# Placing the forget-gate low-part step among the Vector engine's top-k bisection passes

A Trainium2 kernel in raw Bass, reviewed for correctness before it was run.

## The reference

~~~python
import jax, jax.numpy as jnp
from jax import lax
import numpy as np
D_MODEL = 1024
BATCH = 1
SEQ = 1024
DEPTH = 1
D_HEAD = 64
N_HEADS_TOTAL = D_MODEL // D_HEAD
D_MIX = N_HEADS_TOTAL * D_HEAD
N_HEADS_DSA = N_HEADS_TOTAL // 2
N_HEADS_FOX = N_HEADS_TOTAL - N_HEADS_DSA
N_IDX_HEADS = 4
D_IDX = 64
TOP_K_MAX = 256
ROPE_THETA = 500000.0
ROT_DIM = D_HEAD // 4
ROT_DIM_IDX = D_IDX // 4
D_FF = ((8 * D_MODEL // 3 + 255) // 256) * 256
BLOCK_Q_FOX = 128
BLOCK_Q_DSA = 64
N_MOD = 6
RMS_EPS = 1e-6
SPLIT_SIZES = (
    N_HEADS_DSA * D_HEAD,
    N_HEADS_DSA * D_HEAD,
    N_HEADS_DSA * D_HEAD,
    N_IDX_HEADS * D_IDX,
    D_IDX,
    N_IDX_HEADS,
    N_HEADS_FOX * D_HEAD,
    N_HEADS_FOX * D_HEAD,
    N_HEADS_FOX * D_HEAD,
    N_HEADS_FOX,
)
D_IN = int(sum(SPLIT_SIZES))
SPLIT_POINTS = [int(v) for v in np.cumsum(SPLIT_SIZES)[:-1]]
kernel_name = "hymba_dsa_fox_adaln_block"
def rms_norm(x, g):
    xf = x.astype(jnp.float32)
    y = xf * lax.rsqrt(jnp.mean(xf * xf, axis=-1, keepdims=True) + RMS_EPS)
    return (y * g.astype(jnp.float32)).astype(x.dtype)
def modulate(h, shift, scale):
    return h * (1 + scale[:, None, :]) + shift[:, None, :]
def split_heads(a, n):
    return a.reshape(a.shape[0], a.shape[1], n, -1)
def rope_partial(x, positions, rot_dim):
    half = rot_dim // 2
    inv_freq = ROPE_THETA ** (-jnp.arange(0, rot_dim, 2, dtype=jnp.float32) / rot_dim)
    ang = positions.astype(jnp.float32)[..., None] * inv_freq
    cos = jnp.cos(ang)[:, :, None, :]
    sin = jnp.sin(ang)[:, :, None, :]
    xf = x.astype(jnp.float32)
    x1, x2, rest = xf[..., :half], xf[..., half:rot_dim], xf[..., rot_dim:]
    out = jnp.concatenate([x1 * cos - x2 * sin, x2 * cos + x1 * sin, rest], axis=-1)
    return out.astype(x.dtype)
def to_blocks(a, bq):
    b, s = a.shape[0], a.shape[1]
    return a.reshape(b, s // bq, bq, *a.shape[2:]).swapaxes(0, 1)
def from_blocks(a):
    a = a.swapaxes(0, 1)
    return a.reshape(a.shape[0], a.shape[1] * a.shape[2], *a.shape[3:])
def dsa_attention(q, k, v, iq, ik, iw, k_top):
    s_len = q.shape[1]
    scale = D_HEAD ** -0.5
    idx_scale = D_IDX ** -0.5
    key_pos = jnp.arange(s_len)
    ik32 = ik.astype(jnp.float32)
    def one_block(args):
        qb, iqb, iwb, qpos = args
        dots = jnp.einsum('bqhd,bsd->bqhs', iqb.astype(jnp.float32), ik32) * idx_scale
        score = jnp.einsum('bqhs,bqh->bqs', jax.nn.relu(dots), iwb.astype(jnp.float32))
        causal = key_pos[None, :] <= qpos[:, None]
        score = jnp.where(causal[None], score, -jnp.inf)
        _, idx = lax.top_k(score, k_top)
        valid = idx <= qpos[None, :, None]
        k_sel = jax.vmap(lambda kk, ii: kk[ii])(k, idx)
        v_sel = jax.vmap(lambda vv, ii: vv[ii])(v, idx)
        logits = jnp.einsum('bqhd,bqkhd->bhqk', qb, k_sel).astype(jnp.float32) * scale
        logits = jnp.where(valid[:, None], logits, -jnp.inf)
        p = jax.nn.softmax(logits, axis=-1).astype(v.dtype)
        return jnp.einsum('bhqk,bqkhd->bqhd', p, v_sel)
    qpos = jnp.arange(s_len).reshape(s_len // BLOCK_Q_DSA, BLOCK_Q_DSA)
    out = lax.map(one_block, (to_blocks(q, BLOCK_Q_DSA), to_blocks(iq, BLOCK_Q_DSA),
                              to_blocks(iw, BLOCK_Q_DSA), qpos))
    return from_blocks(out)
def fox_attention(q, k, v, log_f):
    s_len = q.shape[1]
    scale = D_HEAD ** -0.5
    cum = jnp.cumsum(log_f, axis=1)
    cum_keys = cum.transpose(0, 2, 1)
    key_pos = jnp.arange(s_len)
    def one_block(args):
        qb, cq, qpos = args
        logits = jnp.einsum('bqhd,bshd->bhqs', qb, k).astype(jnp.float32) * scale
        bias = cq.transpose(0, 2, 1)[..., :, None] - cum_keys[..., None, :]
        causal = key_pos[None, :] <= qpos[:, None]
        logits = jnp.where(causal[None, None], logits + bias, -jnp.inf)
        p = jax.nn.softmax(logits, axis=-1).astype(v.dtype)
        return jnp.einsum('bhqs,bshd->bqhd', p, v)
    qpos = jnp.arange(s_len).reshape(s_len // BLOCK_Q_FOX, BLOCK_Q_FOX)
    out = lax.map(one_block, (to_blocks(q, BLOCK_Q_FOX), to_blocks(cum, BLOCK_Q_FOX), qpos))
    return from_blocks(out)
def hybrid_mixer(h, positions, w_in, b_forget, dsa_norm_g, fox_norm_g, w_out, k_top):
    b, s, _ = h.shape
    proj = h @ w_in
    q_d, k_d, v_d, iq, ik, iw, q_f, k_f, v_f, f_logit = jnp.split(proj, SPLIT_POINTS, axis=-1)
    q_d = rope_partial(split_heads(q_d, N_HEADS_DSA), positions, ROT_DIM)
    k_d = rope_partial(split_heads(k_d, N_HEADS_DSA), positions, ROT_DIM)
    v_d = split_heads(v_d, N_HEADS_DSA)
    iq = rope_partial(split_heads(iq, N_IDX_HEADS), positions, ROT_DIM_IDX)
    ik = rope_partial(ik[:, :, None, :], positions, ROT_DIM_IDX)[:, :, 0, :]
    iw = iw * (N_IDX_HEADS ** -0.5)
    o_d = dsa_attention(q_d, k_d, v_d, iq, ik, iw, k_top).reshape(b, s, -1)
    log_f = jax.nn.log_sigmoid((f_logit + b_forget).astype(jnp.float32))
    o_f = fox_attention(split_heads(q_f, N_HEADS_FOX), split_heads(k_f, N_HEADS_FOX),
                        split_heads(v_f, N_HEADS_FOX), log_f).reshape(b, s, -1)
    y = jnp.concatenate([rms_norm(o_d, dsa_norm_g), rms_norm(o_f, fox_norm_g)], axis=-1)
    return y @ w_out
def swiglu(h, w_gate, w_up, w_down):
    return (jax.nn.silu(h @ w_gate) * (h @ w_up)) @ w_down
def setup_inputs(seed: int = 0) -> dict:
    key = jax.random.key(seed)
    ks = jax.random.split(key, 16)
    f32 = jnp.float32
    nrm = lambda k, shape, s: jax.random.normal(k, shape, f32) * s
    x = jax.random.normal(ks[0], (BATCH, SEQ, D_MODEL), f32)
    c = jax.random.normal(ks[1], (BATCH, D_MODEL), f32)
    offset = jax.random.randint(ks[2], (BATCH, 1), 0, 1024, dtype=jnp.int32)
    positions = (offset + jnp.arange(SEQ, dtype=jnp.int32)[None, :]).astype(jnp.int32)
    return {
        "x": x,
        "c": c,
        "positions": positions,
        "ada_w": nrm(ks[3], (DEPTH, D_MODEL, N_MOD * D_MODEL), 0.5 * D_MODEL ** -0.5),
        "ada_b": nrm(ks[4], (DEPTH, N_MOD * D_MODEL), 0.02),
        "norm_attn_g": 1.0 + nrm(ks[5], (DEPTH, D_MODEL), 0.02),
        "w_in": nrm(ks[6], (DEPTH, D_MODEL, D_IN), D_MODEL ** -0.5),
        "b_forget": 2.0 + nrm(ks[7], (DEPTH, N_HEADS_FOX), 0.5),
        "dsa_norm_g": 1.0 + nrm(ks[8], (DEPTH, N_HEADS_DSA * D_HEAD), 0.02),
        "fox_norm_g": 1.0 + nrm(ks[9], (DEPTH, N_HEADS_FOX * D_HEAD), 0.02),
        "w_out": nrm(ks[10], (DEPTH, D_MIX, D_MODEL), D_MIX ** -0.5),
        "norm_ffn_g": 1.0 + nrm(ks[11], (DEPTH, D_MODEL), 0.02),
        "w_gate": nrm(ks[12], (DEPTH, D_MODEL, D_FF), D_MODEL ** -0.5),
        "w_up": nrm(ks[13], (DEPTH, D_MODEL, D_FF), D_MODEL ** -0.5),
        "w_down": nrm(ks[14], (DEPTH, D_FF, D_MODEL), D_FF ** -0.5),
        "final_norm_g": 1.0 + nrm(ks[15], (D_MODEL,), 0.02),
    }
def reference(x, c, positions, ada_w, ada_b, norm_attn_g, w_in, b_forget, dsa_norm_g,
              fox_norm_g, w_out, norm_ffn_g, w_gate, w_up, w_down, final_norm_g):
    s_len = x.shape[1]
    k_top = min(TOP_K_MAX, s_len // 4)
    c_act = jax.nn.silu(c)
    for l in range(DEPTH):
        mod = c_act @ ada_w[l] + ada_b[l]
        sh1, sc1, g1, sh2, sc2, g2 = jnp.split(mod, N_MOD, axis=-1)
        h = modulate(rms_norm(x, norm_attn_g[l]), sh1, sc1)
        x = x + g1[:, None, :] * hybrid_mixer(h, positions, w_in[l], b_forget[l], dsa_norm_g[l],
                                              fox_norm_g[l], w_out[l], k_top)
        h = modulate(rms_norm(x, norm_ffn_g[l]), sh2, sc2)
        x = x + g2[:, None, :] * swiglu(h, w_gate[l], w_up[l], w_down[l])
    return rms_norm(x, final_norm_g)
_drawn_inputs = setup_inputs
def setup_inputs(seed=0):
    import zlib
    import numpy as np
    out = dict(_drawn_inputs(seed))
    spreads = {}
    factors = {'norm_attn_g': 4.594,
     'dsa_norm_g': 8.0,
     'fox_norm_g': 8.0,
     'norm_ffn_g': 8.0,
     'final_norm_g': 2.867}
    for name, (base, spread) in spreads.items():
        noise = np.random.default_rng([zlib.crc32(name.encode()), seed]).standard_normal(out[name].shape)
        drawn = base * np.exp(spread * noise) if base else spread * noise
        out[name] = __import__('jax').numpy.asarray(drawn.astype(out[name].dtype))
    for name, factor in factors.items():
        out[name] = (out[name] * factor).astype(out[name].dtype)
    return out
~~~

## The kernel before

This version deadlocked:

~~~text
DeadlockException: Deadlock detected!
simulate(): machine quiescent with 43 timeline(s) still parked — deadlock:
  core 0 I-1163: parked on SemWait { wait: SyncWait { sync_type: semaphore, id: 170, ant_name: Some("cumT_ok"), wait_mode: sem_ge_imm, wait_value: Some(2), wait_reg: None }, receive_overhead_ns: 4 }
  core 0 I-145: parked on SemWait { wait: SyncWait { sync_type: semaphore, id: 149, ant_name: Some("pj_ev"), wait_mode: sem_ge_imm, wait_value: Some(23), wait_reg: None }, receive_overhead_ns: 0 }
  core 0 I-3045: parked on SemWait { wait: SyncWait { sync_type: semaphore, id: 163, ant_name: Some("sign_cnt"), wait_mode: sem_ge_imm, wait_value: Some(6), wait_reg: None }, receive_overhead_ns: 7 }
  core 0 I-3047: parked on DeviceAcquire { device: Engine { engine: DVE, component: WAIT_STAGE }, role: OTHER, parts: DeviceParts { mask: 65535, mode: 0 } }
  core 0 I-3049: parked on DeviceAcquire { device: Engine { engine: DVE, component: WAIT_STAGE }, role: OTHER, parts: DeviceParts { mask: 65535, mode: 0 } }
  core 0 I-3051: parked on DeviceAcquire { device: Engine { engine: DVE, component: WAIT_STAGE }, role: OTHER, parts: DeviceParts { mask: 65535, mode: 0 } }
  core 0 I-568: parked on SemWait { wait: SyncWait { sync_type: semaphore, id: 113, ant_name: Some("raw_in0"), wait_mode: sem_ge_imm, wait_value: Some(176), wait_reg: None }, receive_overhead_ns: 8 }
[cut]
~~~

Parts that the change does not touch are left out, as marked.

~~~python
from contextlib import ExitStack
import numpy as np
import concourse.bass as bass
from concourse import mybir
F32 = mybir.dt.float32
F32R = mybir.dt.float32r
I32 = mybir.dt.int32
ALU = mybir.AluOpType
ACT = mybir.ActivationFunctionType
P = 128
SEQ = 1024
D = 1024
TT = SEQ // P
KT = D // P
DH = 64
NH = 8
IH = 4
ROT = DH // 4
HALF = ROT // 2
TOPK = min(256, SEQ // 4)
THETA = 500000.0
EPS = 1e-6
DFF = 2816
FT = DFF // P
FI = FT // 2
BANK = 512
GW = NH * DH
IDXW = IH * DH + DH + IH + NH
COL_IDX = 3 * GW
COL_FOX = COL_IDX + IH * DH + DH + IH
COL_F = COL_FOX + 3 * GW
BIG = 1e30
TINY = 2.0 ** -126
EXPONENTS = [64, 64, 64, 32, 16, 8, 4, 2, 1]
MANTISSA = 23
SIGN_TILES = (6, 7)
BISECT = len(EXPONENTS) + MANTISSA
FORGET_STEP = 2
SOFT = DH ** -0.5
CHUNK_COL = [COL_IDX, COL_FOX, COL_FOX + GW, COL_FOX + 2 * GW, 0, GW, 2 * GW]
NC = len(CHUNK_COL)
PIECES = 4
N_PROJ = NC * PIECES
N_OUT = KT
N_FFN0 = N_PROJ + N_OUT
FIRST_TOPK = TOPK // P
UNITS = 2 * NH * TT
def sel_off(t):
    return P * t * (t + 1) // 2
def proj_order():
# ... lines 51 to 57 left out
    while step < BISECT:
        here = between.setdefault(divmod(at, TT), [])
        for _ in range(1 + (at % 3 == 0)):
            if step < BISECT:
                here.append(("count", step))
                step += 1
                if step == FORGET_STEP:
                    here.append(("forget",))
        at += 1
# ... lines 67 to 75 left out
PROJ_ORDER = proj_order()
RMAGIC = 1.5 * 2.0 ** 23
PI_IN = 3.1415925
INV_FREQ = np.float32(THETA) ** (-np.arange(0, ROT, 2, dtype=np.float32) / ROT)
TWO_PI_A = 6.28125
TWO_PI_B = float(np.float32(round((2 * np.pi - 6.28125) * 2 ** 20) / 2 ** 20))
TWO_PI_C = float(2 * np.pi - 6.28125 - round((2 * np.pi - 6.28125) * 2 ** 20) / 2 ** 20)
ROPE_STEPS = 19
CHOICE_LATE = {t: 2 for t in range(TT)}
MOD_FIRST = 4
MOD_TILES = (1, 3, 5, 7)
MOD_PER_HEAD = len(MOD_TILES)
MOD_HEADS = MOD_FIRST - (-4 * KT // MOD_PER_HEAD)
WO_HEAD = [13, 13, 14, 14, 14, 14, 14, 14]
Y_GROUPS = [(k, half) for ks in (range(KT // 2, KT), range(KT // 2)) for half in range(2) for k in ks]
CHOICE_EARLY = 12
MOD_UNITS = [13 * TT + 5, 13 * TT + 6, 13 * TT + 7, 14 * TT + 5, 14 * TT + 6]
# ... lines 93 to 105 left out
def build(nc, x, c, positions, ada_w, ada_b, norm_attn_g, w_in, b_forget, dsa_norm_g, fox_norm_g,
# ... lines 107 to 110 left out
    qkv = nc.dram_tensor("qkv_scratch", (NC - 1, SEQ, GW), F32, kind="Internal").ap()
    cum_dram = nc.dram_tensor("cum_scratch", (2, NH, SEQ), F32, kind="Internal").ap()
# ... lines 113 to 115 left out
    with ExitStack() as ctx:
        def sem(name):
            return ctx.enter_context(nc.semaphore(name))
        def alloc(stack, name, shape, dt=F32):
            return stack.enter_context(nc.sbuf_tensor(name, shape, dt))
# ... lines 121 to 168 left out
        O = at(0, "O", [P, TT, D])
        g1b = at(32, "g1b", [P, D])
        g2b = at(36, "g2b", [P, D])
        QT = at(40, "QT", [P, 2, SEQ], F32R)
        KA = at(48, "KA", [P, 2, SEQ], F32R)
        KB = at(56, "KB", [P, 2, SEQ], F32R)
        LP = at(64, "LP", [P, 3, SEQ])
        PT = at(76, "PT", [P, 2, SEQ])
# ... lines 177 to 180 left out
        CQ = at(104, "CQ", [P, 2, SEQ], F32R)
        CK = at(112, "CK", [P, 2, SEQ], F32R)
# ... lines 183 to 207 left out
        PS = ctx.enter_context(nc.psum_tensor("PS", [P, 8, BANK], F32))
# ... lines 209 to 321 left out
        SMALL = 16 * 7
        GROUPS = 2 * NH // 4
# ... lines 324 to 787 left out
        def _(dve):
# ... lines 789 to 832 left out
                    dve.wait_ge(nt_hi, g + 1)
                    dve.tensor_tensor(hl[:, k, cols], hf1[:, g % 2, :], hh[:, k, cols].bitcast(F32),
                                      ALU.subtract).then_inc(nt_lo, 1)
            x_over_rms(0)
            dve.wait_ge(mod1_pe, 1)
            dve.tensor_copy(shiftB[:, 0, :], PS[:, 2, 0:KT]).then_inc(mod1_ok, 1)
            dve.scalar_tensor_tensor(out=scaleA[:, 0, :], in0=PS[:, 2, KT:2 * KT], scalar=1.0, in1=gains[:, 0, :],
                                     op0=ALU.add, op1=ALU.mult).then_inc(mod1_ok, 1)
            first_lo(0)
            x_over_rms(1)
            first_lo(1)
            dve.wait_ge(pj_ev, TT)
            dve.wait_ge(rope_sin, 2)
            v4 = idxn[:, :, 0:(IH + 1) * DH].rearrange("p t (h d) -> p t h d", d=DH)
            x1, x2 = v4[:, :, :, 0:HALF], v4[:, :, :, HALF:ROT]
            co = cosT[:].unsqueeze(2).to_broadcast([P, TT, IH + 1, HALF])
            si = sinT[:].unsqueeze(2).to_broadcast([P, TT, IH + 1, HALF])
            tm = [rot[:, i, :].rearrange("p (t h d) -> p t h d", t=TT, h=IH + 1) for i in range(4)]
            for dst, a, b in ((tm[0], x1, co), (tm[1], x2, si), (tm[2], x2, co), (tm[3], x1, si)):
                dve.tensor_tensor(dst, a, b, ALU.mult).then_inc(ir_st, 1)
            dve.wait_ge(ir_st, 4)
            dve.tensor_tensor(x1, tm[0], tm[1], ALU.subtract).then_inc(ir_st, 1)
            dve.tensor_tensor(x2, tm[2], tm[3], ALU.add).then_inc(ir_st, 1)
            dve.tensor_scalar(iws[:], idxn[:, :, (IH + 1) * DH:(IH + 1) * DH + IH], IH ** -0.5, None,
                              ALU.mult).then_inc(ir_st, 1)
            dve.wait_ge(ir_st, 7)
            def index_item(m):
                if m >= 2:
                    dve.wait_ge(ix_pe, 2 * (m - 1))
                if m == 0:
                    k = idxn[:, :, IH * DH:(IH + 1) * DH]
                    dve.tensor_copy(ixs[:, 0], k.unsqueeze(2).to_broadcast([P, TT, 2, DH])).then_inc(ix_ready, 1)
                    return
                q = idxn[:, :, (m - 1) * DH:m * DH]
                dve.tensor_copy(ixs[:, m % 2, :, 0, :].bitcast(F32R), q).then_inc(ix_hi, 1)
                dve.wait_ge(ix_hi, m)
                dve.tensor_tensor(ixs[:, m % 2, :, 1, :], q, ixs[:, m % 2, :, 0, :], ALU.subtract).then_inc(ix_ready, 1)
            index_item(0)
            index_item(1)
            for half in range(2):
                cols = slice(half * BANK, (half + 1) * BANK)
                dve.wait_ge(ix_ev, half + 1)
                dve.tensor_tensor(kbi[:, cols], PS[:, 4 + half, :], kai[:, cols].bitcast(F32), ALU.subtract).then_inc(ix_kb, 1)
            for m in range(2, IH + 1):
                index_item(m)
            fht = [fg[:, i, :].rearrange("p (h t) -> p h t", h=NH) for i in range(4)]
            dve.tensor_tensor(fht[0], idxn[:, :, IDXW - NH:IDXW].rearrange("p t h -> p h t"),
                              bfor[:].unsqueeze(2).to_broadcast([P, NH, TT]), ALU.add).then_inc(fg_v, 1)
            dve.wait_ge(fg_v, 1)
            dve.tensor_scalar(fg[:, 2, :], fg[:, 0, :], 0.0, None, ALU.min).then_inc(fg_v, 1)
            dve.scalar_tensor_tensor(out=fg[:, 1, :], in0=fg[:, 0, :], scalar=-1.0, in1=fg[:, 0, :],
                                     op0=ALU.mult, op1=ALU.min).then_inc(fg_v, 1)
            n_sc = 0
            def score(t):
                nonlocal n_sc
                n = P * (t + 1)
                o = sel_off(t)
                for h in range(IH):
                    dve.wait_ge(sc_relu, n_sc + 1)
                    b = 4 + 2 * (n_sc % 2)
                    v = PS[:, b:b + 2, :].rearrange("p a b -> p (a b)")[:, 0:n]
                    w = iws[:, t, h:h + 1]
                    if h == 0:
                        dve.tensor_scalar(sel[:, o:o + n], v, w, None, ALU.mult).then_inc(sc_done, 1)
                    else:
                        dve.wait_ge(sc_done, n_sc)
                        dve.scalar_tensor_tensor(out=sel[:, o:o + n], in0=v, scalar=w, in1=sel[:, o:o + n],
                                                 op0=ALU.mult, op1=ALU.add).then_inc(sc_done, 1)
                    n_sc += 1
                dve.wait_ge(sc_done, n_sc)
                dve.tensor_tensor(sel[:, o + n - P:o + n], sel[:, o + n - P:o + n], causal[:],
                                  ALU.subtract).then_inc(sc_mask, 1)
            n_tk = 0
            marks = [marks_c]
            c0, c1 = FIRST_TOPK, TT
            s0 = SIGN_TILES[0]
            cnt, lim, cand, step, keep = (bis[:, i, c0:c1] for i in range(5))
            def col(i, t):
                return bis[:, i, t:t + 1]
            def last():
                dve.wait_ge(tk_st, n_tk)
            def did(ins):
                nonlocal n_tk
                ins.then_inc(tk_st, 1)
                n_tk += 1
            def view(t):
                return sel[:, sel_off(t):sel_off(t + 1)]
            def count(t, op, limit):
                if n_tk >= 2:
                    dve.wait_ge(tk_st, n_tk - 1)
                did(dve.tensor_scalar(marks[0][:, n_tk % 2, 0:P * (t + 1)], view(t), limit, 0.0, op, ALU.add,
                                      accum_out=col(0, t)))
            def signed(t):
                n = P * (t + 1)
                dve.wait_ge(sc_mask, t - FIRST_TOPK + 1)
                count(t, ALU.is_ge, 0.0)
                last()
                did(dve.tensor_scalar(col(4, t), col(0, t), float(TOPK), None, ALU.is_ge))
                last()
                did(dve.tensor_scalar(col(5, t), col(4, t), 2.0, -1.0, ALU.mult, ALU.add))
                did(dve.tensor_scalar(col(1, t), col(4, t), float(n + 1 - 2 * TOPK), float(TOPK - 1), ALU.mult, ALU.add))
                last()
                did(dve.tensor_scalar(view(t), view(t), col(5, t), None, ALU.mult))
                last()
                count(t, ALU.is_lt, TINY)
                last()
                did(dve.tensor_tensor(col(4, t), col(1, t), col(0, t), ALU.is_ge))
                last()
                if t in SIGN_TILES:
                    did(dve.tensor_scalar(col(1, t), col(1, t), 2.0, -float(n), ALU.mult, ALU.add))
                ins = dve.tensor_scalar(col(2, t), col(4, t), TINY * 2.0 ** EXPONENTS[0], None, ALU.mult)
                if t == TT - 1:
                    ins.then_inc(cand_ok, 1)
                else:
                    did(ins)
            def bisect(i):
                dve.wait_ge(cand_ok, i + 1)
                for t in range(c0, s0):
                    count(t, ALU.is_lt, col(2, t))
                last()
                dve.wait_ge(sign_cnt, len(SIGN_TILES) * (i + 1))
                did(dve.tensor_tensor(keep, lim, cnt, ALU.is_ge))
                last()
                e = i
                if e < len(EXPONENTS):
                    following = (EXPONENTS + [0])[e + 1]
                    kept, back = 2.0 ** following, 2.0 ** (following - EXPONENTS[e])
                    did(dve.tensor_scalar(keep, keep, kept - back, back, ALU.mult, ALU.add))
                    last()
                    if e + 1 < len(EXPONENTS):
                        dve.tensor_tensor(cand, cand, keep, ALU.mult).then_inc(cand_ok, 1)
                        return
                    did(dve.tensor_tensor(cand, cand, keep, ALU.mult))
                    last()
                    did(dve.tensor_scalar(step, cand, 0.5, None, ALU.mult))
                    last()
                    dve.tensor_tensor(cand, cand, step, ALU.add).then_inc(cand_ok, 1)
                    return
                down = -0.5 if i < BISECT - 1 else -1.0
                did(dve.scalar_tensor_tensor(out=keep, in0=keep, scalar=down, in1=step, op0=ALU.add, op1=ALU.mult))
                last()
                dve.tensor_tensor(cand, cand, keep, ALU.add).then_inc(cand_ok, 1)
                if i < BISECT - 1:
                    did(dve.tensor_scalar(step, step, 0.5, None, ALU.mult))
            def settle():
                def sides(i):
                    return bis[:, i, s0:c1]
                dve.wait_ge(cand_ok, BISECT + 1)
                did(dve.tensor_tensor(sides(6), sides(2), sides(3), ALU.add))
                for t in SIGN_TILES:
                    did(dve.tensor_scalar(col(1, t), col(1, t), 0.5, float(P * (t + 1)) / 2, ALU.mult, ALU.add))
                last()
                for t in SIGN_TILES:
                    count(t, ALU.is_lt, col(6, t))
                last()
                did(dve.tensor_tensor(sides(4), sides(1), sides(0), ALU.is_ge))
                last()
                did(dve.tensor_tensor(sides(4), sides(4), sides(3), ALU.mult))
                last()
                did(dve.tensor_tensor(sides(2), sides(2), sides(4), ALU.add))
                last()
                did(dve.tensor_tensor(bis[:, 6, c0:c1], cand, bis[:, 5, c0:c1], ALU.mult))
            def choose():
                for t in range(c0, c1):
                    v, n = view(t), P * (t + 1)
                    did(dve.tensor_scalar(v, v, col(5, t), None, ALU.mult))
                    last()
                    count(t, ALU.is_gt, col(6, t))
                    last()
                    did(dve.tensor_scalar(col(7, t), col(0, t), -1.0, float(TOPK), ALU.mult, ALU.add))
                    did(dve.tensor_scalar(marks[0][:, 0, 0:n], v, col(6, t), None, ALU.is_equal))
                    last()
                    yield
                    did(dve.tensor_tensor_scan(marks[0][:, 1, 0:n], marks[0][:, 0, 0:n], marks[0][:, 0, 0:n], 0.0, ALU.add,
                                               ALU.bypass))
                    last()
                    did(dve.scalar_tensor_tensor(out=marks[0][:, 0, 0:n], in0=marks[0][:, 1, 0:n], scalar=col(7, t),
                                                 in1=marks[0][:, 0, 0:n], op0=ALU.is_gt, op1=ALU.mult))
                    last()
                    yield
                    did(dve.scalar_tensor_tensor(out=v, in0=v, scalar=col(6, t), in1=marks[0][:, 0, 0:n], op0=ALU.is_lt,
                                                 op1=ALU.add))
                    last()
                    dve.tensor_scalar(v, v, BIG, None, ALU.mult).then_inc(tk_done, 1)
                    yield
            choice = choose()
            def advance(steps):
                for _ in range(steps):
                    next(choice, None)
            for t in range(FIRST_TOPK, TT):
                score(t)
                signed(t)
            dve.wait_ge(fg_a, 2)
            dve.tensor_tensor(fg[:, 3, :], fg[:, 2, :], fg[:, 1, :], ALU.subtract).then_inc(fg_v, 1)
            dve.memset(pre[:, :, 0], 0.0).then_inc(fg_v, 1)
            for t in range(1, TT):
                dve.wait_ge(fg_v, 4 + t)
                dve.tensor_tensor(pre[:, :, t], pre[:, :, t - 1], fht[3][:, :, t - 1], ALU.add).then_inc(fg_v, 1)
            for i in range(BISECT):
                bisect(i)
                if i == FORGET_STEP:
                    dve.wait_ge(cumT_pe, 1)
                    dve.wait_ge(cumT_ok, 1)
                    dve.tensor_tensor(cumT[:, 1, :], PS[0:NH * TT, 5, 0:P], cumT[:, 0, :].bitcast(F32),
                                      ALU.subtract).then_inc(cumT_ok, 1)
            settle()
            advance(CHOICE_EARLY)
            dve.wait_ge(tk_st, n_tk)
            dve.wait_ge(tk_done, CHOICE_EARLY // 3)
            dve.sem_inc(marks_free, 1)
            marks[0] = marks_d
            dve.wait_ge(pj_pe, NC * TT)
            def biased(u):
                hd, t = divmod(u, TT)
                n = P * (t + 1)
                if u >= 3:
                    last = len(halves(P * ((u - 3) % TT + 1))) - 1
                    dve.wait_ge(tp_pe, group_no[("T", u - 3, last)] + 1)
                if hd < NH:
                    dve.wait_ge(strip_ok, 6)
                    bias = strip[:, SEQ - n:]
                else:
                    if t >= FIRST_TOPK:
                        dve.wait_ge(tk_done, t - FIRST_TOPK + 1)
                    bias = sel[:, sel_off(t):sel_off(t + 1)]
                dve.wait_ge(qk_pe, u + 1)
                b = 2 * (u % 2)
                v = PS[:, b:b + 2, :].rearrange("p a b -> p (a b)")[:, 0:n]
                dve.tensor_tensor_reduce(out=LP[:, u % 3, 0:n], in0=v, in1=bias, scale=1.0, scalar=3e38,
                                         op0=ALU.add, op1=ALU.min, accum_out=nmin[:, u:u + 1]).then_inc(lg_done, 1)
            sums_of = [g1b[:], mod23[:, 0, :], mod23[:, 1, :], g2b[:]]
            def modulation(n):
                i, k = divmod(n, KT)
                if n == 0:
                    dve.wait_ge(mod_bias_in, 64)
                dve.wait_ge(mod_in[n % 2], 16 * (n // 2 + 1))
                if n >= 1:
                    dve.wait_ge(md_done, n)
                dve.scalar_tensor_tensor(out=sums_of[i], in0=adar[:, n % 2, :], scalar=cact[:, k:k + 1], in1=sums_of[i],
                                         op0=ALU.mult, op1=ALU.add).then_inc(md_done, 1)
            def key_lo(hd, part):
                n = group_no[("P", hd, part)]
                cols = slice((part % 2) * BANK, (part % 2 + 1) * BANK)
                dve.wait_ge(tp_ev, n + 1)
                dve.tensor_tensor(KB[:, hd % 2, cols], PS[:, 4 + n % 2, :], KA[:, hd % 2, cols].bitcast(F32),
                                  ALU.subtract).then_inc(kb_ev, 1)
            def normalise(hd):
                col = GW + hd * DH if hd < NH else (hd - NH) * DH
                units = slice(hd * TT, (hd + 1) * TT)
                dve.wait_ge(pv_pe, (hd + 1) * TT)
                dve.reciprocal(rinv[:, units], sums[:, units]).then_inc(rv_ok, 1)
                dve.wait_ge(rv_ok, hd + 1)
                dve.tensor_tensor(O[:, :, col:col + DH], PS[:, 6 + hd % 2, :].rearrange("p (t d) -> p t d", t=TT),
                                  rinv[:, units].unsqueeze(2).to_broadcast([P, TT, DH]), ALU.mult).then_inc(on_done, 1)
            def twice(hd):
                g = hd // 4
                dve.wait_ge(rotated, g - 1)
                dve.wait_ge(tp_pe, group_no[("P", hd - 1, 3)] + 1)
                k = Kn[g % 2][:, :, (hd % 4) * DH:(hd % 4 + 1) * DH]
                dve.tensor_copy(kd[:], k.unsqueeze(2).to_broadcast([P, TT, 2, DH])).then_inc(kd_ready, 1)
            def square(t, col, width, part):
                if part != (1, 0) or t:
                    dve.wait_ge(ysum, n_sq[0])
                v = O[:, t, col:col + width]
                dve.tensor_tensor_reduce(out=junk[:, 0:width], in0=v, in1=v, scale=1.0, scalar=0.0, op0=ALU.mult,
                                         op1=ALU.add, accum_out=stat[:, part[0], part[1] * TT + t:part[1] * TT + t + 1]
                                         ).then_inc(ysum, 1)
                n_sq[0] += 1
            n_sq = [0]
            def scaled(t, kind):
                v = O[:, t, kind * GW:(kind + 1) * GW]
                r = kind * TT + t
                dve.tensor_scalar(v, v, rstd[:, 1, r:r + 1], None, ALU.mult).then_inc(yn_ok, 1)
            LATE = 2 * DH
            key_lo(0, 2)
            key_lo(0, 3)
            for s in range(UNITS):
                hd, t = divmod(s, TT)
                if t == 0 and NH <= hd < 2 * NH - 1:
                    twice(hd + 1)
                if t in (3, 4) and hd + 1 < 2 * NH:
                    key_lo(hd + 1, t - 1)
                biased(s)
                if t == 5 and hd >= 1:
                    normalise(hd - 1)
                if hd == 10:
                    square(t, GW, GW, (2, 1))
                if hd == 12:
                    scaled(t, 1)
                if hd == 15:
                    square(t, 0, GW - LATE, (2, 0))
                if hd == 11 and t == 5:
                    dve.wait_ge(yroot, 1)
                    dve.reciprocal(rstd[:, 1, TT:2 * TT], stat[:, 3, TT:2 * TT]).then_inc(yrstd, 1)
                    dve.wait_ge(yrstd, 1)
                if MOD_FIRST <= hd < MOD_HEADS and t in MOD_TILES:
                    modulation(len(MOD_TILES) * (hd - MOD_FIRST) + MOD_TILES.index(t))
                advance(CHOICE_LATE.get(t, 0))
            normalise(2 * NH - 1)
            dve.wait_ge(on_done, 2 * NH)
            for t in range(TT):
                square(t, GW - LATE, LATE, (4, 0))
            dve.wait_ge(ysum, n_sq[0])
            dve.tensor_tensor(stat[:, 2, 0:TT], stat[:, 2, 0:TT], stat[:, 4, 0:TT], ALU.add).then_inc(ysum, 1)
            dve.wait_ge(tp_ev, group_no[("M", 4)] + 1)
            dve.tensor_copy(shiftB[:, 1, :], modc[:, 0:KT]).then_inc(md_ev, 1)
            dve.scalar_tensor_tensor(out=scaleA[:, 1, :], in0=modc[:, KT:2 * KT], scalar=1.0, in1=gains[:, 2, :],
                                     op0=ALU.add, op1=ALU.mult).then_inc(md_ev, 1)
            dve.wait_ge(yroot, 2)
            dve.reciprocal(rstd[:, 1, 0:TT], stat[:, 3, 0:TT]).then_inc(yrstd, 1)
            dve.wait_ge(yrstd, 2)
            for t in range(TT):
                scaled(t, 0)
            for g, (k, half) in enumerate(Y_GROUPS):
                cols = slice(half * BANK, (half + 1) * BANK)
                dve.wait_ge(yt_act, g + 1)
                dve.wait_ge(yt_hi, g + 1)
                dve.tensor_tensor(yl[:, k, cols], hf2[:, g % 2, :], yh[:, k, cols].bitcast(F32), ALU.subtract).then_inc(yt_lo, 1)
            dve.wait_ge(md_ev, 2)
            for s in range(TT + 2):
                if s < TT:
                    t = s
                    dve.wait_ge(xr_in[t % 2], 16 * (t // 2 + 1))
                    for nh in range(2):
                        q = 2 * t + nh
                        cols = slice(nh * BANK, (nh + 1) * BANK)
                        dve.wait_ge(op_pe, q + 1)
                        dve.tensor_tensor(tmp[:, q % 2, :], PS[:, q % 4, :], g1b[:, cols], ALU.mult).then_inc(op_mul, 1)
                        dve.wait_ge(op_mul, q + 1)
                        dve.tensor_tensor(O[:, t, cols], tmp[:, q % 2, :], xr[:, t % 2, cols], ALU.add).then_inc(x1_ok, 1)
                    dve.wait_ge(h2_root, t + 1)
                    dve.reciprocal(rstd[:, 2, t:t + 1], stat[:, 1, t:t + 1]).then_inc(h2_rstd, 1)
                    dve.wait_ge(h2_rstd, t + 1)
                    dve.tensor_scalar(xr[:, t % 2, :], O[:, t, :], rstd[:, 2, t:t + 1], None, ALU.mult).then_inc(h2_xn, 1)
                if s >= 2:
                    t = s - 2
                    for kh in range(2):
                        g = 2 * t + kh
                        dst = (slice(None), slice(4 * kh, 4 * kh + 4), slice(t * P, (t + 1) * P))
                        src = hf2[:, g % 2, :].rearrange("p (k n) -> p k n", k=4)
                        dve.wait_ge(h2_act, g + 1)
                        dve.tensor_copy(yh[dst], src).then_inc(h2_hi, 1)
                        dve.wait_ge(h2_hi, g + 1)
                        dve.tensor_tensor(yl[dst], src, yh[dst].bitcast(F32), ALU.subtract).then_inc(h2_lo, 1)
            def gated(i, par, first=False):
                for a in range(2):
                    for hf in range(2):
                        idx = 4 * i + 2 * a + hf
                        dve.wait_ge(silu_ok, idx + 1)
                        dve.wait_ge(u_pe, idx + 1)
                        if not (first and a == 0):
                            dve.wait_ge(gu_ready, idx - 1)
                        dve.tensor_tensor(gf[:, hf, :], PS[:, 2 + hf, :], sil[:, hf, :], ALU.mult).then_inc(mul_ok, 1)
                    for hf in range(2):
                        idx = 4 * i + 2 * a + hf
                        cols = slice(hf * BANK, (hf + 1) * BANK)
                        dve.wait_ge(gu_hi, idx + 1)
                        dve.tensor_tensor(gul[par][:, a, cols], gf[:, hf, :], guh[par][:, a, cols].bitcast(F32),
                                          ALU.subtract).then_inc(gu_ready, 1)
            def gather(i):
                for r in range(16):
                    q = 16 * i + r
                    t, nh = divmod(r, 2)
                    cols = slice(nh * BANK, (nh + 1) * BANK)
                    dve.wait_ge(dn_pe, 16 + q + 1)
                    dve.tensor_tensor(tmp[:, r % 2, :], PS[:, 4 + r % 4, :], g2b[:, cols], ALU.mult).then_inc(dn_mul, 1)
                    dve.wait_ge(dn_mul, q + 1)
                    dve.tensor_tensor(O[:, t, cols], tmp[:, r % 2, :], O[:, t, cols], ALU.add).then_inc(acc_ok, 1)
            dve.sem_inc(acc_ok, 16)
            gated(0, 0, True)
            with dve.Fori(1, FI, 2) as i0:
                for odd in range(2):
                    gated(i0 + odd, 1 - odd)
                    gather(i0 + odd - 1)
            gather(FI - 1)
            dve.wait_ge(fgain_in, 16)
            for t in range(TT):
                dve.wait_ge(fin_root, t + 1)
                dve.reciprocal(rstd[:, 3, t:t + 1], stat[:, 1, t:t + 1]).then_inc(fin_rstd, 1)
                dve.wait_ge(fin_rstd, t + 1)
                dve.scalar_tensor_tensor(out=O[:, t, :], in0=O[:, t, :], scalar=rstd[:, 3, t:t + 1],
                                         in1=raw2[:, 0, :], op0=ALU.mult, op1=ALU.mult).then_inc(fin_ok, 1)
        @block.tensor
        def _(pe):
            def three(dst, left, right, first, last):
                pe.matmul(dst, left[0], right[0], start=first, stop=False)
                pe.matmul(dst, left[0], right[1], start=False, stop=False)
                return pe.matmul(dst, left[1], right[0], start=False, stop=last)
            def turn_x(half):
                for k in range(KT):
                    g = half * KT + k
                    pe.wait_ge(xn_ok, 4 * (half + 1))
                    if g >= 4:
                        pe.wait_ge(nt_act, g - 3)
                    for i in range(4):
                        last = pe.transpose(PS[:, 4 + g % 4, i * P:(i + 1) * P], xs[:, 4 * half + i, k * P:(k + 1) * P],
                                            ident[:])
                    last.then_inc(nt_pe, 1)
            pe.wait_ge(const_ok, 4)
            pe.wait_ge(acc1_ok, KT)
            for j in range(2 * KT):
# ... lines 1234 to 1282 left out
            def cumulative():
                pe.wait_ge(sc_done, IH * (TT - FIRST_TOPK))
                pe.wait_ge(fg_v, 4 + TT)
                pe.wait_ge(sign_cnt, len(SIGN_TILES) * FORGET_STEP)
                pe.matmul(PS[:, 4, 0:NH * TT], tri[:], fg[:, 3, :], start=True, stop=False)
                pe.matmul(PS[:, 4, 0:NH * TT], ones[:], pre[:].rearrange("p h t -> p (h t)"), start=False,
# ... lines 1289 to 1463 left out
_INS = ['x', 'c', 'positions', 'ada_w', 'ada_b', 'norm_attn_g', 'w_in', 'b_forget', 'dsa_norm_g', 'fox_norm_g', 'w_out',
        'norm_ffn_g', 'w_gate', 'w_up', 'w_down', 'final_norm_g']
def kernel(**inputs):
# ... lines 1467 to 1472 left out
    for name in _INS:
        a = _np.ascontiguousarray(inputs[name])
        arrays[f"in_{name}_dram"] = a
        args.append(nc.dram_tensor(f"in_{name}_dram", a.shape, _mybir.dt.from_np(a.dtype), kind="ExternalInput").ap())
    args.append(nc.dram_tensor("out_dram", (1, SEQ, D), _mybir.dt.float32, kind="ExternalOutput").ap())
# ... lines 1478 to 1481 left out
~~~

## The change

The kernel overlaps the DSA top-k bisection with the input projections. The Vector engine counts tiles 2 to 5 and another engine's sign counts cover tiles 6 and 7. After `FORGET_STEP` counts, the forget-gate prefix sums are formed on the Tensor engine, transposed into PSUM bank 5 and split into high and low parts in `cumT`. The change runs the Vector engine's low-part subtraction right after bisection pass `FORGET_STEP - 1`, so that it follows the same two counts that precede the "forget" entry in the projection order.

~~~diff
--- before.py
+++ after.py
@@ -1029,9 +1029,9 @@
                 dve.wait_ge(fg_v, 4 + t)
                 dve.tensor_tensor(pre[:, :, t], pre[:, :, t - 1], fht[3][:, :, t - 1], ALU.add).then_inc(fg_v, 1)
             for i in range(BISECT):
                 bisect(i)
-                if i == FORGET_STEP:
+                if i == FORGET_STEP - 1:
                     dve.wait_ge(cumT_pe, 1)
                     dve.wait_ge(cumT_ok, 1)
                     dve.tensor_tensor(cumT[:, 1, :], PS[0:NH * TT, 5, 0:P], cumT[:, 0, :].bitcast(F32),
                                       ALU.subtract).then_inc(cumT_ok, 1)
~~~

## The check

The check is the build for the chip, then a run in the instruction-level simulator with its race detector on. The run must end, and the outputs must be finite and agree with the reference within bounds. The ways it can end:

A. it passes
B. a data race: two accesses to the same memory (SBUF, PSUM or DRAM) that nothing orders, a PSUM bank conflict among them
C. a semaphore race: a wait that different increments can meet, or an increment or clear that is not ordered with a wait and can change what the wait sees
D. deadlock or hang: instructions wait on each other for ever, whether the build finds the cycle, the simulator stops, or the run times out
E. NaN or inf turns up in an output or on the way
F. wrong values: finite, but they differ from the reference by more than the check allows
G. a read of memory that was never written or still holds another tile's data, or an access out of bounds
H. the build refuses the kernel: no space, an operand or instruction that the hardware rules do not allow, or a check of the builder such as low-precision accumulation
I. the chip stops the program with an error

## The review, before the run

**Deadlock (first risk).** `proj_order` appends counts 0 and 1; `step` then equals `FORGET_STEP = 2`, and `("forget",)` is appended before count 2. Pass `i` of `bisect` waits `sign_cnt >= len(SIGN_TILES) * (i + 1)`.

- Before: the subtraction followed pass 2, which needs `sign_cnt` 6, so it needed count 2. The dump shows the Vector engine parked on `sign_cnt >= 6` and another stream on `cumT_ok >= 2`. From the instruction numbers, I-1163 is most likely ScalarE in its forget step, ahead of count 2. That closes the cycle.
- After: the subtraction follows pass 1, which needs `sign_cnt` 4. Counts 0 and 1 supply it.
- Ahead of its first matmul, `cumulative()` waits for three things. `sc_done` 24 is 4 heads × 6 tiles. `fg_v` 12 is 3 + 1 + 1 + 7, all before the bisection loop. `sign_cnt` 4 comes from the two counts. None depends on a later Vector instruction.
- The high copy must increment `cumT_ok` to 1; the subtraction makes it 2 and releases the parked stream. Count 2 then needs `cand_ok` 3, which is `signed(7)` plus passes 0 and 1, all issued before the new wait.

The `pj_ev >= 23` and `raw_in0 >= 176` waits look like consequences. The parked stream stops evacuating projections, the store queue stops, and the next weight load is never issued.

**Remaining passes.** Count `s` needs pass `s-1`, which needs count `s-1`, so there is no cycle. `cand_ok` ends at 1 + 32 = 33, which `settle` expects as `BISECT + 1`. Four counts per three projection tiles take 24 tiles. From about tile 21 that ends near tile 44 of 56.

**PSUM banks 4 and 5.** Scores use banks 4 to 7, and `cumulative()` waits for all 24 `sc_done`. The Vector read of `PS[0:NH * TT, 5, 0:P]` is ordered behind the transpose by `cumT_pe`. The Trainium skill page "PSUM — Partial Sum Buffer" says different engines touching one bank and quadrant together is an error. If the sign counts use these banks as scratch, `sign_cnt` 4 on the way in and `cumT_ok` 2 on the way out bracket the forget step. The move weakens neither.

**`cumT`.** The high plane is read after `cumT_ok` 1, the low plane is written once, and consumers need 2. The two increments are ordered by the Vector engine's own wait, so no different increment can satisfy either wait.

**`bis` rows.** `cand` is written only after the sign counts of that pass arrived. The next sign count waits for `cand_ok`, after `keep` has read `cnt`. The subtraction touches no `bis` row and leaves `n_tk` unchanged, so the `tk_st` arithmetic holds. Vector read-after-write pairs keep explicit waits through `last()` or `cand_ok`. The skill page "VectorE: DVE Perf Modes" reports stale same-engine reads on trn2 where no such wait stands between two consecutive Vector operations.

**Selection scratch.** `CHOICE_EARLY = 12` is four tiles of three yields, so `tk_done >= 4` matches before `marks[0] = marks_d`. Tiles 6 and 7 start in the new buffer.

**Numerics and build.** The instruction is identical: same operands, dtypes and shape, at another point. The high/low split is unchanged. The strict versus tied sign count is repaired in `settle()` as before.

**Least trust.** Everything past pass 2 did not complete in the preceding run: the projection tail, the hand-placed SBUF aliases, and the attention prologue's reuse of banks 4 and 5. The ScalarE forget body and much of the Tensor stream are not shown. An older fault there could surface now, most likely as a race or a second stall. No visible line shows one.

Chances: A 71%, B 8%, C 3%, D 8%, E 1%, F 5%, G 2%, H 1%, I 1%.

Forecast: A.

## The result

The version passed the check. It also gave the right result on a Trainium2 chip.

## Why

**The cycle in the earlier version.** In Vector program order, `bisect(0)`, `bisect(1)` and `bisect(2)` came first, then the subtraction that raises `cumT_ok` for the low plane. `bisect(2)` contains `dve.wait_ge(sign_cnt, len(SIGN_TILES) * (i + 1))`, which is 2 × 3 = 6. The dump shows exactly that wait parked: I-3045, `sign_cnt`, value 6.

In `proj_order`, counts 0 and 1 are appended, `step` becomes 2, and `here.append(("forget",))` runs before count 2. The dump shows I-1163 parked on `cumT_ok` at value 2. A stream that does the forget work before count 2 and waits there for the low plane cannot supply the sixth `sign_cnt`. The Vector engine, placed before its subtraction, cannot supply the second `cumT_ok`. Each waits for the other.

**Why the new place works.** With `if i == FORGET_STEP - 1:` the subtraction follows `bisect(1)`, whose threshold is 2 × 2 = 4. Counts 0 and 1 supply it, and both stand ahead of the forget entry. The Tensor engine's `pe.wait_ge(sign_cnt, len(SIGN_TILES) * FORGET_STEP)` is also 4.

Its other waits ahead of the first matmul are met earlier in Vector order: `sc_done` 4 × 6 = 24, and `fg_v` 3 + 1 + 1 + 7 = 12. `cand_ok` stands at 1 from `signed(7)` plus 2 from the two passes, so count 2 has its candidate before the Vector engine stops for `cumT_pe`.

**The data.** The subtraction reads `PS[0:NH * TT, 5, 0:P]` behind `dve.wait_ge(cumT_pe, 1)`, and `cumT[:, 0, :]` behind `dve.wait_ge(cumT_ok, 1)`. In `cumulative()` the Tensor engine writes bank 4 after waiting for all 24 `sc_done`, so the Vector reads of the scores are over. The subtraction touches no `bis` row and does not change `n_tk`, so the `last()` and `cand_ok` arithmetic is untouched. `cand_ok` still ends at 1 + 32 = 33, the value `settle` awaits as `BISECT + 1`.

**What the runs decide.** The two versions differ in one condition. The first stopped with the two waits above; the second ended, agreed with the reference and showed no race. That makes the position of the subtraction the cause of the deadlock.

**Small slips, not run.** Appending `("forget",)` one count earlier would put the subtraction and `cumulative()` behind a count that follows the forget entry, and the cycle would return if the waiting stream also produces the counts. Moving the subtraction ahead of `bisect(0)` would leave `cand_ok` at 1, so count 1 could not start if it needs 2, and `sign_cnt` would never reach 4. The place after `bisect(0)` looks free of this cycle too, since `cand_ok` is then 2.

**Not settled.** The engine of I-1163, the exact line of its wait and the code that raises `sign_cnt` are in lines left out. The waits on `pj_ev` and `raw_in0` vanished with the change, which fits their being consequences, but the path from the cycle to each is not shown.

## On a chip

The version also gave the right result on a Trainium2 chip, which does not settle other timings or inputs than that run's. The skill page "VectorE: DVE Perf Modes" reports stale same-engine reads on trn2 where no semaphore stands between two consecutive Vector operations; in the changed block explicit waits precede the subtraction's reads, while the lines left out cannot be judged from this.

## The review in hindsight

The forecast was right. The deciding step was to read the order of `proj_order` against the threshold in `bisect`: "the subtraction followed pass 2, which needs `sign_cnt` 6, so it needed count 2", then "pass 1, which needs `sign_cnt` 4. Counts 0 and 1 supply it." It went on to check that the Tensor engine's three waits ahead of its first matmul and `cand_ok` 3 need no later Vector instruction, which rules out a new cycle among the waits shown.

Two statements were weaker than they read. "From the instruction numbers, I-1163 is most likely ScalarE" rests on numbers that name no engine; the cycle needs that count 2 stands behind that wait, whichever engine it is on. "From about tile 21" has no printed line of the code behind it, though the parked wait on `pj_ev` at 23 fits it and the rate of four counts per three tiles does follow from `1 + (at % 3 == 0)`.

The 8% kept for a second stall was fair, since the earlier run had stopped at the third pass and said nothing about what follows.

## What to carry to other kernels

When two hand-ordered streams exchange results in both directions, write out each one's program order and check, for every wait, that its producer stands before any wait that depends on the waiter. Compare a step's place in one stream's schedule with its place in the other as counts: here a step after two counts had been placed behind a wait for a third. In a deadlock dump, look first for two waits whose producers stand behind each other; the other parked waits may only be consequences.
